# A change to a kernel

A Trainium2 kernel in raw Bass. Each change is traced through the code before it is run; then its result is given, and at the end why.

## The inputs

From the reference program:

~~~python
D_MODEL = 1024
BATCH = 1
SEQ = 512
DEPTH = 1
N_META = 16
BLOCK_Q = 128
RMS_EPS = 1e-6
MLA_HEADS = 16
MLA_Q_RANK = 256
MLA_KV_RANK = 128
MLA_NOPE_DIM = 64
MLA_ROPE_DIM = 32
MLA_V_DIM = 64
MLA_WIDTH = MLA_HEADS * MLA_V_DIM
MLA_SCALE = 1.0 / math.sqrt(MLA_NOPE_DIM + MLA_ROPE_DIM)
ROPE_THETA = 10000.0
FOX_HEADS = 16
FOX_HEAD_DIM = 64
FOX_WIDTH = FOX_HEADS * FOX_HEAD_DIM
FOX_SCALE = 1.0 / math.sqrt(FOX_HEAD_DIM)
IN_SPLITS = (MLA_Q_RANK, MLA_KV_RANK, MLA_ROPE_DIM, MLA_WIDTH,
             FOX_WIDTH, FOX_WIDTH, FOX_WIDTH, FOX_HEADS, FOX_WIDTH,
             D_MODEL, D_MODEL)
IN_WIDTH = sum(IN_SPLITS)
DEPTH_2 = 2
EPS = 1e-6
CONV_WIDTH = 3
A_HEADS = 8
A_HEAD_DIM = 64
A_WIDTH = A_HEADS * A_HEAD_DIM
POOL_WINDOWS = (2, 4, 8, 16)
B_GROUPS = len(POOL_WINDOWS)
B_GROUP_DIM = 128
B_WIDTH = B_GROUPS * B_GROUP_DIM
EVEN_IN = 3 * A_WIDTH + B_WIDTH
EVEN_MIX = A_WIDTH + B_WIDTH
CHUNK = 128
C_HEADS = 8
C_HEAD_DIM = 128
C_WIDTH = C_HEADS * C_HEAD_DIM
def setup_inputs(seed=0):
    out = dict(first_inputs(seed))
    for name, value in second_inputs(seed + 1).items():
        if name != "x":
            out[name + "_2"] = value
    return out
def setup_inputs(seed=0):
    import zlib
    import numpy as np
    out = dict(_drawn_inputs(seed))
    spreads = {}
    factors = {'sgu_norm_2': 4.754, 'b_spatial_2': 3.314, 'b_conv_ffn_2': 6.063}
    for name, (base, spread) in spreads.items():
        noise = np.random.default_rng([zlib.crc32(name.encode()), seed]).standard_normal(out[name].shape)
        drawn = base * np.exp(spread * noise) if base else spread * noise
        out[name] = __import__('jax').numpy.asarray(drawn.astype(out[name].dtype))
    for name, factor in factors.items():
        out[name] = (out[name] * factor).astype(out[name].dtype)
    return out
~~~

## The kernel

This version passes the check below. Parts that the changes do not touch are left out, as marked.

~~~python
from contextlib import ExitStack
import math
import numpy as np
import concourse.bass as bass
from concourse import mybir
F32 = mybir.dt.float32
F32R = mybir.dt.float32r
BF16 = mybir.dt.bfloat16
ACT = mybir.ActivationFunctionType
ALU = mybir.AluOpType
AX = mybir.AxisListType
P = 128
D = 1024
KT = D // P
SEQ = 512
META = 16
LEN = SEQ + META
HALF = LEN // 2
NQ = SEQ // P
EPS = 1e-6
# ... lines 21 to 26 left out
MLA_SCALE = 1.0 / math.sqrt(NOPE + ROPE)
# ... lines 28 to 30 left out
W_CQ = 0
W_CKV = W_CQ + Q_RANK
W_KPE = W_CKV + KV_RANK
W_ZM = W_KPE + ROPE
W_FQ = W_ZM + D
W_FK = W_FQ + D
W_FV = W_FK + D
W_F = W_FV + D
W_ZF = W_F + HEADS
W_GA = W_ZF + D
W_GB = W_GA + D
GROUPS = 4
DFF = 2816
FT = DFF // P
# ... lines 45 to 47 left out
VEC_ROWS = (("pre_g", 8), ("q_g", 2), ("kv_g", 1), ("post_g", 8), ("mix_g", 16), ("ffn_g", 16),
            ("pool_scale", 4), ("sgu_g", 8), ("conv_a", 12), ("final_g", 8))
FFN_ROWS = 4 * FT
# ... lines 51 to 54 left out
def vec_column(name, k=0):
    at = 0
    for n, rows in VEC_ROWS:
# ... lines 58 to 61 left out
N_VEC = sum(r for _, r in VEC_ROWS)
def plan_units():
    kinds, first = [], {}
    def phase(name, *ks):
        first[name] = len(kinds)
        kinds.extend(ks)
# ... lines 68 to 86 left out
KINDS, FIRST = plan_units()
def hybrid_blocks_kernel(nc, a, rope_t, consts, out):
    forget_dram = nc.dram_tensor("forget_rows", [HEADS, 2, LEN], F32, kind="Internal").ap()
    with ExitStack() as ctx:
# ... lines 91 to 93 left out
        def sem(name):
            if name not in sems:
                sems[name] = ctx.enter_context(nc.semaphore(name))
            return sems[name]
        ps = ctx.enter_context(nc.psum_tensor("ps", [P, 8 * 512], F32))
        def bank(b, lo=0, hi=512, rows=slice(0, P)):
            return ps[rows, b * 512 + lo:b * 512 + hi]
# ... lines 101 to 105 left out
        tmp = sb("tmp", [P, 5120])
# ... lines 107 to 110 left out
        vec = sb("vec", [P, N_VEC + 2 * FFN_ROWS])
        st = sb("stats", [P, 64])
        ident = cst[:, 0:128]
# ... lines 114 to 136 left out
        vs_r, at = view(ra, at, NQ, 2, D)
        ws_r = [view(ra, at + 2 * D * t, 2, D)[0] for t in range(NQ - 1)] + [view(ra, (KT - 2) * 2 * SEQ, 2, D)[0]]
        a_r, _ = view(ra, 0, FT, 2, SEQ)
        prob, at = view(tmp, 0, 2, LEN)
        v_f, _ = view(tmp, at, 1, LEN)
        rot, at = view(tmp, at, 1, SEQ)
        rt, at = view(tmp, at, 1, SEQ)
        prob_m, at = view(tmp, at, NQ, P)
        rope_s, at = view(tmp, at, 2, LEN)
        rbc, at = view(tmp, 0, 1, SEQ)
        acc, at = view(tmp, at, 1, SEQ)
        sq, at = view(tmp, at, 2, SEQ)
        rest = at
        sig, _ = view(tmp, rest, 4, SEQ)
        gpad, at = view(tmp, rest, 2, 516)
        cnv, at = view(tmp, at, 2, SEQ)
        hid, at = view(tmp, at, 1, SEQ)
        cpad, at = view(tmp, rest, 1, 516)
        ecv, at = view(tmp, at, 1, SEQ)
        zpad, at = view(tmp, at, 3, 8 + SEQ)
        wst, at = view(tmp, rest, 1, D)
        bbc, at = view(tmp, at, 1, D)
        odt, at = view(tmp, at, 2, SEQ)
        y_out = [tmp[:, lo:lo + D] for lo in (rest, rest + D, rest + 2 * D, 0)]
        x_again = [tmp[:, rest + D * b:rest + D * (b + 1)] for b in (2, 0, 1, 2)]
        y_bufs = [odt[:, 0, :], odt[:, 1, :], wst[:, 0, 0:SEQ], wst[:, 0, SEQ:D]]
        h = big[:, 0:KT, :]
        m2 = big[:, KT:16, :]
        ssx, rsx = st[:, 0:5], st[:, 5:10]
# ... lines 166 to 169 left out
        sd = st[:, 58:63]
        cqd, cqr = st[:, 10:14], st[:, 14:18]
        HI, LO = 0, 1
        PASSES = ((HI, HI), (HI, LO), (LO, HI))
        def vcol(name, k=0):
            c = vec_column(name) + k
            return vec[:, c:c + 1] if isinstance(k, int) else vec[:, bass.ds(c, 1)]
        def ffn_vec(layer, row, f):
            c = N_VEC + layer * FFN_ROWS + row * FT + f
            return vec[:, c:c + 1] if isinstance(f, int) else vec[:, bass.ds(c, 1)]
# ... lines 180 to 192 left out
        def w_load(sp, c, parts, i=0, k=0):
            if c >= 2 or k:
                sp.wait_ge(sem("w_lo"), num(c, i, k) - 1)
            for dst, src in parts:
                sp.dma_start(dst(raw[:, c % 2, :]), src).then_inc(sem(f"w_load{c % 2}"), 16)
# ... lines 198 to 218 left out
        def w_hi(act, c, i=0, k=0, kind=None):
# ... lines 220 to 223 left out
            act.wait_ge(sem(f"w_load{c % 2}"), 32 * (c // 2 + 1) + (i * (32 * half) if k else 0))
            if c >= 2:
                act.wait_ge(sem("w_used"), num(c, i, k) - 1)
            pieces = split_pairs(kind, raw[:, c % 2, :], wsp[:, c % 2, HI, :])
            for n, (src, dst) in enumerate(pieces):
                ins = act.copy(dst, src)
            ins.then_inc(sem("w_hi"), 1)
        def w_lo(dve, c, i=0, k=0, kind=None):
# ... lines 232 to 234 left out
            dve.wait_ge(sem("w_hi"), num(c, i, k) + 1)
# ... lines 236 to 240 left out
        def w_ready(pe, c, i=0, k=0):
            pe.wait_ge(sem("w_lo"), num(c, i, k) + 1)
        def w_tile(c, part, k, width=P):
            return wsp[:, c % 2, part, k * P:k * P + width]
        def panel(dram, col, rows=KT, row0=0):
            halves = [(rows // 2, rows), (0, rows // 2)]
            out_ = []
            for lo, hi in halves:
                src = dram[(row0 + lo) * P:(row0 + hi) * P, bass.ds(col, P)] if not isinstance(col, int) \
                    else dram[(row0 + lo) * P:(row0 + hi) * P, col:col + P]
                out_.append((lambda r, lo=lo, hi=hi: r[:, lo * P:hi * P].rearrange("p (k n) -> p k n", k=hi - lo),
                             src.rearrange("(k p) n -> p k n", p=P)))
            return out_
        def product(pe, out_ap, c, moving, ks=range(KT), start=True, stop=True, n0=0, ready=None):
            last = None
            total = [(k, ws, ms) for k in ks for ws, ms in PASSES]
            for n, (k, ws, ms) in enumerate(total):
                if ready and n % len(PASSES) == 0:
                    ready(k)
                last = pe.matmul(out_ap, w_tile(c, ws, k - n0), moving(k, ms),
                                 start=start and n == 0, stop=stop and n == len(total) - 1,
                                 skip_group_check=True)
            return last
        def u_real(k, part):
            return u[:, k, part, META:LEN]
        PRO = FIRST["pro"]
# ... lines 267 to 272 stand in the diff
        ksq = bigf[:, 0:3 * LEN].rearrange("p (t n) -> p t n", t=3)
        dg = bigf[:, 4 * LEN:5 * LEN]
        ckv_n = bigf[:, 3 * LEN:4 * LEN]
        kn = bigf[:, 5 * LEN:7 * LEN].rearrange("p (t n) -> p t n", t=2)
# ... lines 277 to 279 left out
        junk2 = bigf[:, 6 * D + 6 * P:7 * D + 6 * P]
# ... lines 281 to 285 left out
        def dma_x(sp):
            for t in range(NQ):
                sp.dma_start(nat[:, t, :], a["x"][0, t * P:(t + 1) * P, :]).then_inc(sem(f"x_in{t}"), 16)
                if t == 0:
# ... lines 290 to 297 stand in the diff
                       "final_g": a["final_norm_2"].rearrange("(a n) -> a n", a=1)}[name]
                sp.dma_start(stage[rows:rows + n, 0, :], src.rearrange("a (k p) -> (a k) p", p=P)) \
                    .then_inc(sem("vec_in"), 16)
                rows += n
            for layer in range(2):
                sp.dma_start(stage[0:3 * FT, 1 + layer, :],
                             a["conv_ffn_2"][layer].rearrange("a (k p) -> (a k) p", p=P)).then_inc(sem("vec_in"), 16)
                sp.dma_start(stage[3 * FT:4 * FT, 1 + layer, :],
                             a["b_conv_ffn_2"][layer:layer + 1].rearrange("a (k p) -> (a k) p", p=P)) \
                    .then_inc(sem("vec_in"), 16)
        def dma_rope(sp):
            sp.dma_start(fbias, a["fox_forget_b"].rearrange("a h -> h a"), allow_slow_non_contiguous=True) \
                .then_inc(sem("rope_in"), 16)
# ... lines 311 to 347 stand in the diff
                act.activation(u[:, k, HI, META:LEN], bank(k), ACT.Copy, scale=vcol("pre_g", k)) \
                    .then_inc(sem("u_hi"), 1)
                if k == 5:
                    w_hi(act, PRO + 1)
            act.copy(ident_b[:], ident).then_inc(sem("cst_r"), 1)
            act.copy(mask_b[:], cst[:, 128:256]).then_inc(sem("cst_r"), 1)
            w_hi(act, PRO + 2)
# ... lines 355 to 357 left out
            act.activation(fe, fe, ACT.Exp, scale=-1.0).then_inc(sem("f_act"), 1)
            act.wait_ge(sem("f_act"), 2)
            act.activation(fe, fe, ACT.Ln, bias=1.0).then_inc(sem("f_act"), 1)
            w_hi(act, PRO + 3)
            act.activation(ksq[:, 0, 0:SEQ], bank(2), ACT.Square).then_inc(sem("c_sq"), 1)
# ... lines 363 to 367 left out
            act.activation(cqr[:, 0:1], rsx[:, 0:1], ACT.Sqrt)
            act.wait_ge(sem("w_used"), PRO + 3)
            act.activation(ksq[:, 1, 0:SEQ], bank(3), ACT.Square).then_inc(sem("c_sq"), 1)
            w_hi(act, PRO + 4)
# ... lines 372 to 374 left out
            act.activation(cqd, bank(6, 0, NQ), ACT.Sqrt, scale=1.0 / (Q_RANK * MLA_SCALE ** 2),
                           bias=EPS / MLA_SCALE ** 2).then_inc(sem("c_sd"), 1)
# ... lines 377 to 381 left out
            act.wait_ge(sem("w_used"), PRO + 4)
            for half in range(2):
                ins = act.activation(ksq[:, 2, half * HALF:(half + 1) * HALF], bank(4 + half, 0, HALF), ACT.Square)
            ins.then_inc(sem("c_sq"), 1)
            w_hi(act, PRO + 5)
            act.wait_ge(sem("c_sum"), 2)
            act.activation(sd, bank(7, 0, 5), ACT.Sqrt, scale=1.0 / KV_RANK, bias=EPS).then_inc(sem("c_sd"), 1)
# ... lines 389 to 394 left out
        def pool_prologue(pool):
            pool.memset(ones[:], 1.0).then_inc(sem("ones"), 1)
            pool.memset(v_t.bitcast(F32), 0.0)
            pool.memset(v_m.bitcast(F32), 0.0).then_inc(sem("pads"), 1)
            pool.wait_ge(sem("pads"), 1)
            for n, rows in enumerate((q_t, k_t, q_t, k_t)):
                pool.memset(rows[64:96, 1 + 2 * (n // 2)].bitcast(F32), 0.0).then_inc(sem("rope_pads"), 1)
# ... lines 402 to 408 stand in the diff
                if c == PRO + 4:
                    pool_forget(pool)
# ... lines 411 to 420 stand in the diff
                dve.reciprocal(rsx[rows, t:t + 1], sd[rows, t:t + 1]).then_inc(sem("x_rs"), 1)
                dve.wait_ge(sem("x_rs"), n + 1)
# ... lines 423 to 440 stand in the diff
            dve.tensor_tensor(u[:, :, LO, 0:META], mt, u[:, :, HI, 0:META], ALU.subtract).then_inc(sem("u_lo"), 1)
            for k in range(KT):
                dve.wait_ge(sem("u_hi"), k + 2)
                dve.scalar_tensor_tensor(out=u[:, k, LO, META:LEN], in0=bank(k), scalar=vcol("pre_g", k),
                                         in1=u[:, k, HI, META:LEN], op0=ALU.mult, op1=ALU.subtract) \
                    .then_inc(sem("u_lo"), 1)
            halves = [(b, slice(half * HALF, (half + 1) * HALF)) for half, b in enumerate((0, 1))]
            dve.wait_ge(sem("w_used"), PRO + 1)
            dve.wait_ge(sem("rope_in"), 48)
            for b, cols in halves:
                ins = dve.tensor_scalar(fx[:, cols], bank(b, 0, HALF, rows=slice(0, HEADS)), fbias, None, ALU.add)
            ins.then_inc(sem("f_x"), 1)
            for s in range(2):
                for b, cols in halves:
                    ins = dve.tensor_tensor(kro[64:96, s, cols], bank(b, 0, HALF, rows=slice(32 + 32 * s, 64 + 32 * s)),
                                            rope_s[64:96, s, cols], ALU.mult)
            ins.then_inc(sem("kpe_t"), 1)
            dve.wait_ge(sem("kpe_t"), 1)
# ... lines 459 to 464 stand in the diff
            dve.wait_ge(sem("f_dve"), 1)
            dve.wait_ge(sem("ones"), 1)
            dve.tensor_tensor_scan(fx, ones[0:HEADS, 0:1].to_broadcast([HEADS, LEN]), fm, 0.0, ALU.mult, ALU.add) \
                .then_inc(sem("f_dve"), 1)
# ... lines 469 to 476 left out
            dve.tensor_tensor(dg[:, 0:SEQ].rearrange("p (t n) -> p t n", t=NQ),
                              ident.rearrange("p (a n) -> p a n", a=1).to_broadcast([P, NQ, P]),
                              cqr.rearrange("p (t a) -> p t a", a=1).to_broadcast([P, NQ, P]), ALU.mult) \
                .then_inc(sem("c_dg"), 1)
# ... lines 481 to 486 stand in the diff
            for t in range(2):
                dve.wait_ge(sem("c_hi"), 1 + t)
                dve.tensor_tensor(cq_r[:, t, LO, :], kn[:, t, 0:SEQ], cq_r[:, t, HI, :], ALU.subtract) \
                    .then_inc(sem("c_lo"), 1)
            dve.wait_ge(sem("c_sd"), 2)
            dve.reciprocal(rsx, sd).then_inc(sem("c_rs"), 1)
            dve.wait_ge(sem("c_rs"), 2)
            dve.tensor_tensor(dg[:, 0:SEQ].rearrange("p (t n) -> p t n", t=NQ),
                              ident.rearrange("p (a n) -> p a n", a=1).to_broadcast([P, NQ, P]),
                              rsx[:, 0:NQ].rearrange("p (t a) -> p t a", a=1).to_broadcast([P, NQ, P]), ALU.mult)
            dve.tensor_scalar(dg[:, SEQ:LEN], ident[:, P - META:P], rsx[:, 4:5], None, ALU.mult) \
                .then_inc(sem("c_dg"), 1)
            dve.wait_ge(sem("c_rb"), 2)
            for half in range(2):
                cols = slice(half * HALF, (half + 1) * HALF)
                ins = dve.scalar_tensor_tensor(out=ckv_n[:, cols], in0=bank(4 + half, 0, HALF), scalar=vcol("kv_g"),
                                               in1=ksq[:, 2, cols], op0=ALU.mult, op1=ALU.mult)
            ins.then_inc(sem("c_n"), 1)
# ... lines 505 to 547 stand in the diff
            pe.wait_ge(sem("c_sq"), 2)
            for t in range(NQ):
                for k in range(2):
                    ins = pe.matmul(bank(6, t, t + 1), ksq[:, k, t * P:(t + 1) * P], ones[:, 0:1],
                                    start=k == 0, stop=k == 1)
# ... lines 553 to 558 stand in the diff
            pe.wait_ge(sem("c_rb"), 1)
            for t in range(5):
                lo = t * P if t < NQ else LEN - P
                ins = pe.matmul(bank(7, t, t + 1), ksq[:, 2, lo:lo + P], ones[:, 0:1], start=True, stop=True)
# ... lines 563 to 575 left out
        def scored(b):
            i = b % NQ
            if i < NQ - 1:
                return bank(B_S + i % 2, 0, META + n_real(b))
            return ps[:, B_S * 512:(B_S + 2) * 512].rearrange("p (a n) -> p a n", a=2)[:, :, 0:HALF]
        def probs(b):
            i = b % NQ
            if i < NQ - 1:
                return prob[:, b % 2, 0:META + n_real(b)]
# ... lines 585 to 587 left out
        def pe_scores(pe, pr, b, fox, par, turn):
# ... lines 589 to 612 left out
            if i < NQ - 1:
                n = META + n_real(b)
                for m, (qs, ks) in enumerate(PASSES):
                    pe.matmul(bank(B_S + i % 2, 0, n), q_i[qs], k_t[rows, slot, ks, 0:n], start=m == 0, stop=False,
# ... lines 617 to 619 left out
            else:
                for half in range(2):
                    for m, (qs, ks) in enumerate(PASSES):
                        pe.matmul(bank(B_S + half, 0, HALF), q_i[qs], k_t[rows, slot, ks, half * HALF:(half + 1) * HALF],
# ... lines 624 to 627 left out
        def pe_transposes(pe, pr, b):
# ... lines 629 to 631 left out
            for j in range(b % NQ + 1):
                ins = pe.transpose(bank(B_T, j * P, (j + 1) * P),
                                   prob[:, b % 2, META + j * P:META + (j + 1) * P], ident)
            ins.then_inc(sem("transposed"), 1)
        def pe_transposes_meta(pe, pr):
            pe.wait_ge(sem("pm_copied"), 8 * pr + 8)
            for i in range(NQ):
                ins = pe.transpose(bank(B_S + 1, i * P, (i + 1) * P), prob_m[:, i, :], ident)
# ... lines 640 to 642 left out
        def pe_values(pe, pr, par, hh, blocks=range(NQ)):
# ... lines 644 to 648 left out
            for j in blocks:
                for n, (vs, pp) in enumerate(PASSES):
# ... lines 651 to 653 left out
            if hh == 1:
                pe.wait_ge(sem("pm_split"), pr + 1)
                for n, (vs, pp) in enumerate(PASSES):
# ... lines 657 to 659 left out
        def mla_q(pe, b, c, tile):
            for n, (k, ws, ms) in enumerate([(k, ws, ms) for k in range(2) for ws, ms in PASSES]):
                g = 2 * k + tile
                ins = pe.matmul(bank(b), wsp[:, c % 2, ws, g * P:(g + 1) * P], cq_r[:, k, ms, :],
# ... lines 664 to 667 left out
        def products_mla(pe, s, c, kk=0, i=0):
            later = not (isinstance(s, int) and s == 0)
            qkv, zm, zf = mla_units(s, c)
            def k_and_meta():
                if later:
                    w_ready(pe, qkv, i, kk)
# ... lines 674 to 679 left out
                for n, (ws, ms) in enumerate(PASSES):
                    for half in range(2):
                        pe.matmul(bank(2 + half, 0, HALF), wk[ws], ckv_r[:, ms, half * HALF:(half + 1) * HALF],
                                  start=n == 0, stop=n == 2)
                for n, (ws, ms) in enumerate(PASSES):
                    ins = pe.matmul(bank(B_META, V_META, V_META + P), ckv_r[:, ms, 0:P], wv[ws],
                                    start=n == 0, stop=n == 2)
                ins.then_inc(sem("k_done"), 1)
            def q_rope():
                if not later:
                    w_ready(pe, qkv)
# ... lines 691 to 695 left out
            def v():
                pe.wait_ge(sem("rotating"), s + 1)
                wv = [wsp[:, qkv % 2, part, 640:768] for part in range(2)]
                for t in range(NQ):
                    for n, (ws, ms) in enumerate(PASSES):
                        ins = pe.matmul(bank(1, t * P, (t + 1) * P), ckv_r[:, ms, META + t * P:META + (t + 1) * P],
                                        wv[ws], start=n == 0, stop=n == 2)
                ins.then_inc(sem("w_used"), 1)
            def z(b, c, ks):
                if ks[0] == 0:
                    w_ready(pe, c, i, kk)
# ... lines 707 to 710 left out
                ins = product(pe, bank(b), c, u_real, ks, start=ks[0] == 0, stop=ks[-1] == KT - 1)
                if ks[-1] == KT - 1:
                    ins.then_inc(sem("w_used"), 1)
            def z_mla(*ks):
                z(2, zm, ks)
            def z_fox(*ks):
                z(0, zf, ks)
# ... lines 718 to 729 left out
        def products_fox(pe, s, c, kk=0, i=0):
            def feature(j, k):
                if k == 0:
                    w_ready(pe, c + j, i, kk)
# ... lines 734 to 743 left out
                if j == 0:
                    ins = product(pe, bank(1), c, u_real, (k,), start=k == 0, stop=k == KT - 1)
                else:
                    banks = ((0, 3), (2, 1))[j - 1]
                    for n, (ws, ms) in enumerate(PASSES):
                        for half, b in enumerate(banks):
                            ins = pe.matmul(bank(b, 0, HALF), w_tile(c + j, ws, k),
                                            u[:, k, ms, half * HALF:(half + 1) * HALF],
# ... lines 752 to 754 left out
                    ins.then_inc(sem("w_used"), 1)
# ... lines 756 to 759 left out
        def products_gates(pe):
            def part(b):
                j, q = divmod(b, 4)
                if q == 0:
                    w_ready(pe, MIX + j)
                if b == 0:
                    pe.wait_ge(sem("k_split"), STEPS)
                ins = product(pe, bank(j), MIX + j, u_real, (2 * q, 2 * q + 1), start=q == 0, stop=q == 3)
                if q == 3:
                    ins.then_inc(sem("w_used"), 1)
            return [lambda b=b: part(b) for b in range(8)]
        def fox_v_transposes(pe, s):
            pe.wait_ge(sem("v_copied"), s - PAIRS + 1)
            for t in range(NQ):
                pe.transpose(bank(2, t * P, (t + 1) * P), v_f[:, 0, META + t * P:META + (t + 1) * P], ident)
            pe.transpose(bank(B_META, V_META, V_META + P, rows=slice(0, META)), v_f[:, 0, 0:META], ident) \
# ... lines 776 to 799 left out
        def act_exp(act, pr, b):
# ... lines 801 to 804 left out
            act.activation(probs(b), scored(b), ACT.Exp, bias=neg[:, b:b + 1], accum_out=rs[:, b:b + 1]) \
# ... lines 806 to 820 left out
            act.wait_ge(sem("w_used"), num(c, i, kk) + 1)
# ... lines 822 to 829 left out
        def k_pieces(gemm, par):
            slot = 2 * par
            banks = (2, 3) if gemm == "mla" else (0, 3)
            return [(bank(b, 0, HALF, rows=slice(64 * hh, 64 * hh + 64)), k_t[0:HD, slot + hh],
                     slice(half * HALF, (half + 1) * HALF)) for half, b in enumerate(banks) for hh in range(2)]
        def v_pieces(part, gemm, par):
# ... lines 836 to 838 left out
            for hh in range(2):
                out_.append((bank(B_META, V_META + 64 * hh, V_META + 64 * hh + 64, rows=slice(0, META)),
                             v_m[32 * hh:32 * hh + META, par, part, 64 * hh:64 * hh + 64]))
# ... lines 842 to 845 left out
        def act_q(act, s, c, gemm, par, kk=0, i=0):
# ... lines 847 to 849 left out
                act.wait_ge(sem("w_used"), num(c, i, kk) + 1)
            old_scores_done(act, s)
            for src, dst in q_pieces(gemm, par):
                ins = act.copy(dst[:, HI, :], src) if gemm == "mla" else \
                    act.activation(dst[:, HI, :], src, ACT.Copy, scale=FOX_SCALE)
# ... lines 855 to 866 left out
                act.wait_ge(sem("w_used"), num(c + 1, i, kk) + 1)
# ... lines 868 to 872 left out
            act.wait_ge(sem("w_used"), num(c + 2, i, kk) + 1)
# ... lines 874 to 885 left out
                act.wait_ge(sem("w_used"), num(mla_units(s, c)[0], i, kk) + 1)
# ... lines 887 to 893 left out
        O_ORDER = EARLY_O + tuple(t for t in range(16) if t not in EARLY_O)
# ... lines 895 to 904 left out
        def act_first(act, c, nxt):
            act_z(act, 0, 6, c)
            w_hi(act, c + 2)
# ... lines 908 to 911 left out
            w_hi(act, nxt)
            act_z(act, PAIRS, 7, c + 2)
        def act_step(act, s, attn, gemm, par, c, kk=0, i=0, nxt=None):
# ... lines 915 to 918 left out
            for b in range(8):
                act_exp(act, pr, b)
                if gemm == "gates":
                    if b in (0, 5):
                        w_hi(act, MIX + (1 if b == 0 else 2))
# ... lines 924 to 1211 left out
        def pe_mix(pe):
            def body(n, first, last):
                for j in range(2 if first else 0, 4):
# ... lines 1215 to 1223 left out
                    ks = [t for t in O_ORDER if t < KT] if first and j == 2 else range(KT)
                    product(pe, bank(j), c, moving, ks, ready=ready).then_inc(sem("w_used"), 1)
            loop(pe, KT, body)
        def act_mix(act):
            act.wait_ge(sem("gated"), STEPS)
            o_split_hi(act, O_ORDER[len(EARLY_O):])
            def body(n, first, last):
                for j in range(2):
                    act.wait_ge(sem("w_used"), MIX + j + 1 + 4 * n)
# ... lines 1233 to 1237 left out
                if last:
                    for k in range(KT - 1):
                        act.wait_ge(sem("mixed"), k + 1)
                        act.copy(u[:, k, HI, META:LEN], h[:, k, :]).then_inc(sem("mr_hi"), 1)
                act.wait_ge(sem("w_used"), MIX + 3 + 4 * n)
                w_hi(act, MIX + 4, n, 4, "full")
                act.wait_ge(sem("w_used"), MIX + 4 + 4 * n)
                w_hi(act, MIX + 5, n, 4, "full")
                if last:
                    act.wait_ge(sem("mixed"), KT)
                    act.copy(u[:, KT - 1, HI, META:LEN], h[:, KT - 1, :]).then_inc(sem("mr_hi"), 1)
# ... lines 1249 to 1254 left out
        def dve_mix(dve):
            dve.wait_ge(sem("w_lo"), MIX + 4)
            o_split_lo(dve, O_ORDER[len(EARLY_O):])
            def body(n, first, last):
# ... lines 1259 to 1265 left out
                    dve.wait_ge(sem("w_used"), MIX + j + 3 + 4 * n)
# ... lines 1267 to 1273 left out
                dve.tensor_tensor(dst, s2, s3, ALU.add).then_inc(sem("mixed"), 1)
# ... lines 1275 to 1297 left out
                            .then_inc(sem("w_used"), 1)
# ... lines 1299 to 1305 left out
                                .then_inc(sem("w_used"), 1)
# ... lines 1307 to 1310 left out
        def load_residual(sp, name, dram, after_first=None):
# ... lines 1312 to 1324 left out
        def act_residual(act, name, gain, tag):
            c0, per = FIRST[name], res_units(name)
            def body(i, first, last):
                for j in range(2):
                    for m in range(per):
                        c = c0 + per * j + m
                        act.wait_ge(sem("w_used"), num(c, i, 2 * per) + 1)
# ... lines 1332 to 1341 left out
                    if gain:
                        hn = h[:, idx(n), :]
                        dst = u[:, n, HI, META:LEN] if isinstance(n, int) else u[:, bass.ds(n, 1), HI, META:LEN]
                        act.activation(dst, hn, ACT.Copy, scale=vcol(*gain_at(gain, n))).then_inc(sem("hs_hi"), 1)
                    sqj = sq[:, j, :] if isinstance(n, int) else sq[:, j:j + 1, :]
                    act.activation(sqj, h[:, idx(n), :], ACT.Square).then_inc(sem("squared"), 1)
# ... lines 1348 to 1350 left out
        def dve_residual(dve, name, gain, tag):
            c0, per = FIRST[name], res_units(name)
            def body(i, first, last):
                for j in range(2):
# ... lines 1355 to 1361 left out
                    dve.wait_ge(sem("w_used"), num(c0 + per * j + per - 1, i, 2 * per) + 1)
                    hn = h[:, idx(n), :]
                    b = bank(j) if isinstance(n, int) else bank(j).rearrange("p (a n) -> p a n", a=1)
                    dve.tensor_tensor(hn, b, hn, ALU.add).then_inc(sem("h_tile"), 1)
# ... lines 1366 to 1411 left out
        def act_stats(act, tag, bc=True, tok=False):
            act.wait_ge(sem("summed"), norms_done(tag))
            if tok:
                act.activation(sstok, bank(6, 0, NQ), ACT.Sqrt, scale=1.0 / D, bias=EPS).then_inc(sem("rms_tok"), 1)
            if bc:
                act.activation(rbc[:, 0, :], bank(7), ACT.Sqrt, scale=1.0 / D, bias=EPS).then_inc(sem("rms"), 1)
# ... lines 1418 to 1435 left out
        def pe_out(pe):
            for n in range(KT):
# ... lines 1438 to 1443 left out
                        .then_inc(sem("w_used"), 1)
                else:
                    product(pe, bank(n % 4), OUT + n, u_real, range(KT - 1), stop=False)
                    pe_token_sums(pe, "out", 6, False)
                    product(pe, bank(n % 4), OUT + n, u_real, (KT - 1,), start=False).then_inc(sem("w_used"), 1)
# ... lines 1449 to 1462 left out
        def act_out(act):
            act.activation(rtok[:, 0:1], ones[:, 0:1], ACT.Sqrt)
            for n in range(KT):
                act.wait_ge(sem("w_used"), OUT + n + 1)
                if n >= 2:
                    act.wait_ge(sem("acc_done"), n - 1)
                act.activation(sq[:, n % 2, :], bank(n % 4), ACT.Square).then_inc(sem("squared"), 1)
# ... lines 1470 to 1476 left out
            act.activation(sstok, bank(6, 0, NQ), ACT.Sqrt, scale=1.0 / D, bias=EPS).then_inc(sem("rms"), 1)
# ... lines 1478 to 1480 left out
            for n in range(KT):
# ... lines 1482 to 1486 left out
                act.activation(sq[:, n % 2, :], h[:, n, :], ACT.Square).then_inc(sem("squared"), 1)
        POOL_SCALED = (1, 3, 5)
        def dve_out(dve):
# ... lines 1490 to 1501 left out
            def scale(n):
                scaled[n] = len(scaled) + 1
                dve.tensor_tensor(m2[:, n, :], m2[:, n, :], bank(7), ALU.mult).then_inc(sem("res"), 1)
            def add(n):
# ... lines 1506 to 1509 left out
                dve.scalar_tensor_tensor(out=h[:, n, :], in0=m2[:, n, :], scalar=vcol("post_g", n),
                                         in1=h[:, n, :], op0=ALU.mult, op1=ALU.add).then_inc(sem("h_tile"), 1)
# ... lines 1512 to 1558 left out
        def pe_even(pe):
# ... lines 1560 to 1567 left out
                        ins.then_inc(sem("w_used"), 1)
# ... lines 1569 to 1576 left out
            product(pe, bank(2), EZ + 2, u_real, range(4, KT), start=False).then_inc(sem("w_used"), 1)
            w_ready(pe, EZ + 3)
            product(pe, bank(3), EZ + 3, u_real).then_inc(sem("w_used"), 1)
            for g in range(GROUPS):
                for j in range(3):
# ... lines 1582 to 1587 left out
                    product(pe, bank(4 + j), conv_unit(g) + j, u_real).then_inc(sem("w_used"), 1)
# ... lines 1589 to 1596 left out
        def act_even(act):
# ... lines 1598 to 1612 left out
            act.activation(sstok, bank(6, 0, NQ), ACT.Sqrt, scale=1.0 / D, bias=EPS).then_inc(sem("rms"), 1)
# ... lines 1614 to 1636 left out
                    act.wait_ge(sem("w_used"), POOL + 1)
# ... lines 1638 to 1663 left out
                dve.wait_ge(sem("w_used"), EZ + g + 1)
# ... lines 1665 to 1686 left out
                dve.wait_ge(sem("w_used"), conv_unit(g) + 1)
# ... lines 1688 to 1692 left out
                dve.wait_ge(sem("w_used"), conv_unit(g) + 2)
# ... lines 1694 to 1701 left out
                dve.wait_ge(sem("w_used"), conv_unit(g) + 3)
# ... lines 1703 to 1765 left out
        def pe_ffn(pe, layer, tag):
            c0 = FIRST[("ffn", layer)]
            def body(i, first, last):
                for j in range(4):
# ... lines 1770 to 1772 left out
                    if not first:
                        f = 2 * i + j // 2
                        pe.wait_ge(sem("ffn_g_read" if j % 2 == 0 else "ffn_a_done"), FT * layer + f - 1)
                    product(pe, bank(j), c0 + j, u_real, ready=h_ready(pe, tag) if first and j == 0 else None) \
                        .then_inc(sem("w_used"), 1)
# ... lines 1778 to 1780 left out
        def act_ffn(act, layer, tag):
            c0 = FIRST[("ffn", layer)]
            act_stats(act, tag)
            act.wait_ge(sem("ffn_gz"), layer + 1)
            def body(i, first, last):
                for j in range(2):
                    f = 2 * i + j
                    c = c0 + 2 * j
                    act.wait_ge(sem("w_used"), num(c, i, 4) + 1)
                    w_hi(act, c + 2 + i * 4) if last and j else w_hi(act, c + 2, i, 4, "full")
                    act.wait_ge(sem("ffn_g_read"), FT * layer + f + 1)
                    if not first:
                        act.wait_ge(sem("ffn_a_done"), FT * layer + f - 1)
                    act.activation(cnv[:, j, :], gpad[:, j, 0:SEQ], ACT.Copy, scale=ffn_vec(layer, 0, f)) \
                        .then_inc(sem("ffn_tap"), 1)
                    act.wait_ge(sem("ffn_conv"), 2 * FT * layer + 2 * f + 2)
                    act.activation(cnv[:, j, :], cnv[:, j, :], ACT.Silu, bias=ffn_vec(layer, 3, f)) \
                        .then_inc(sem("ffn_silu"), 1)
                    act.wait_ge(sem("w_used"), num(c + 1, i, 4) + 1)
                    w_hi(act, c + 3 + i * 4) if last and j else w_hi(act, c + 3, i, 4, "full")
                    act.wait_ge(sem("ffn_a_done"), FT * layer + f + 1)
# ... lines 1802 to 1804 left out
        def pool_ffn(pool, layer, tag):
            pool.wait_ge(sem("rbc"), norms_done(tag))
            def body(i, first, last):
                for j in range(2):
                    pool.wait_ge(sem("ffn_silu"), FT * layer + 2 * i + j + 1)
# ... lines 1810 to 1812 left out
        def dve_ffn(dve, layer, tag):
# ... lines 1814 to 1816 left out
            def body(i, first, last):
                for j in range(2):
                    f = 2 * i + j
                    c = c0 + 2 * j
                    dve.wait_ge(sem("w_used"), num(c, i, 4) + 1)
                    if not first:
                        dve.wait_ge(sem("ffn_conv"), 2 * FT * layer + 2 * f - 2)
# ... lines 1824 to 1826 left out
                    dve.wait_ge(sem("ffn_tap"), FT * layer + f + 1)
                    for tap in (1, 2):
                        dve.scalar_tensor_tensor(out=cnv[:, j, :], in0=gpad[:, j, tap:tap + SEQ],
                                                 scalar=ffn_vec(layer, tap, f), in1=cnv[:, j, :],
                                                 op0=ALU.mult, op1=ALU.add).then_inc(sem("ffn_conv"), 1)
                        if tap == 1:
                            dve.wait_ge(sem("ffn_conv"), 2 * FT * layer + 2 * f + 1)
                    w_lo(dve, c + 3 + i * 4) if last and j else w_lo(dve, c + 3, i, 4, "full")
                    dve.wait_ge(sem("ffn_scaled"), FT * layer + f + 1)
                    dve.wait_ge(sem("w_used"), num(c + 1, i, 4) + 1)
                    if not (first and j == 0):
                        dve.wait_ge(sem("ffn_a_lo"), FT * layer + f)
                    dve.tensor_tensor(hid[:, 0, :], bank(2 * j + 1), cnv[:, j, :], ALU.mult) \
                        .then_inc(sem("ffn_a_done"), 1)
                    dve.wait_ge(sem("ffn_a_hi"), FT * layer + f + 1)
# ... lines 1842 to 1863 left out
        def pe_odd(pe):
# ... lines 1865 to 1883 left out
                ins.then_inc(sem("w_used"), 1)
# ... lines 1885 to 1891 left out
            def u_product(n):
                w_ready(pe, OU + n)
                pe.wait_ge(sem("ov_read"), n + 1) if n < 4 else pe.wait_ge(sem("ou_read"), n - 3)
                product(pe, bank(n % 4), OU + n, u_real).then_inc(sem("w_used"), 1)
# ... lines 1896 to 1912 left out
        def act_odd(act):
            act_stats(act, "down0", bc=True, tok=True)
            for m in range(2 * KT):
                act.wait_ge(sem("w_used"), OV + m + 1)
                w_hi(act, OV + m + 2)
                for n in V_CHUNKS.get(m, ()):
# ... lines 1919 to 1924 left out
                    act.activation(v, bank(4 * half + t), ACT.Gelu, scale=rtok[:, t:t + 1]).then_inc(sem("ov_read"), 1)
# ... lines 1926 to 1929 left out
                    act.activation(sq[:, 0, :], v, ACT.Square, accum_out=ssv_part[:, n:n + 1]).then_inc(sem("sqv"), 1)
                if m == 10:
                    act.wait_ge(sem("ssv"), 1)
                    act.activation(ssv, ssv, ACT.Sqrt, scale=1.0 / D, bias=EPS).then_inc(sem("sdv"), 1)
# ... lines 1934 to 1949 left out
        def dve_odd(dve):
# ... lines 1951 to 1959 left out
            for m in range(1, 2 * KT):
# ... lines 1961 to 1966 left out
                if m == 10:
                    dve.wait_ge(sem("sqv"), 2 * NQ)
                    dve.tensor_tensor(ssv, ssv_part[:, 0:4], ssv_part[:, 4:8], ALU.add).then_inc(sem("ssv"), 1)
# ... lines 1970 to 1980 left out
                    dve.wait_ge(sem("w_used"), OU + n + 1)
                    dve.tensor_tensor(m2[:, n, :], bank(n % 4), rbc[:, 0, :], ALU.mult).then_inc(sem("ou_read"), 1)
            for hd in range(C_HEADS):
# ... lines 1984 to 1990 left out
                dve.scalar_tensor_tensor(out=y.rearrange("p (t n) -> p t n", t=NQ),
# ... lines 1992 to 1994 left out
                                         op0=ALU.mult, op1=ALU.add).then_inc(sem("gate"), 1)
# ... lines 1996 to 2050 left out
        def act_final(act):
            act.wait_ge(sem("summed"), norms_done("down1"))
            act.activation(sstok, bank(0, 0, NQ), ACT.Sqrt, scale=1.0 / D, bias=EPS).then_inc(sem("rms_tok"), 1)
# ... lines 2054 to 2156 left out
def constant_tables():
    i = np.arange(P)
    ident = np.eye(P, dtype=np.float32)
# ... lines 2160 to 2185 left out
~~~

## The check

Each version is built for the chip and then run in the instruction-level simulator with its race detector on. The run must end, and the outputs must be finite and agree with the reference within bounds. A version can fail by a data race, a semaphore race, a deadlock, NaN or inf, wrong values, a read of memory that it has not written, or a refusal by the build. The simulator fills memory that was never written with NaN and refuses most reads of bytes that still belong to an earlier tile.

## Change 1, to the kernel above

~~~diff
--- before.py
+++ after.py
@@ -267,6 +267,7 @@
         nat = big.rearrange("p a b -> p (a b)")[:, 0:5 * D].rearrange("p (t d) -> p t d", t=5)
         junk = big.rearrange("p a b -> p (a b)")[:, 5 * D:6 * D]
         stage = tmp[:, 0:3 * P].rearrange("p (s n) -> p s n", s=3)
+        stage_g = tmp[0:KT, 3 * P:4 * P]
         w_in = a["w_in"][0]
         bigf = big.rearrange("p a b -> p (a b)")
         mt = bigf[:, 6 * D + 5 * P:6 * D + 6 * P].rearrange("p (k n) -> p k n", k=KT)
@@ -290,8 +291,8 @@
                     sp.dma_start(cst[:], consts).then_inc(sem("cst_in"), 16)
         def dma_vectors(sp):
             rows = 0
-            for name, n in VEC_ROWS:
-                src = {"pre_g": a["pre_norm_g"], "q_g": a["mla_q_norm_g"], "kv_g": a["mla_kv_norm_g"],
+            for name, n in VEC_ROWS[1:]:
+                src = {"q_g": a["mla_q_norm_g"], "kv_g": a["mla_kv_norm_g"],
                        "post_g": a["post_norm_g"], "mix_g": a["norm_mix_2"], "ffn_g": a["norm_ffn_2"],
                        "pool_scale": a["pool_scale_2"], "sgu_g": a["sgu_norm_2"],
                        "conv_a": a["conv_a_2"][0],
@@ -311,37 +312,41 @@
             for rows in (64, 96):
                 sp.dma_start(rope_s[rows:rows + 32, :, :], rope_t.rearrange("(s p) n -> p s n", s=2)) \
                     .then_inc(sem("rope_in"), 16)
-        N_VEC_DMA = 16 * (len(VEC_ROWS) + 4)
+        N_VEC_DMA = 16 * (len(VEC_ROWS) + 3)
         def load_prologue(sp):
             dma_x(sp)
             w_load(sp, PRO, [
                 (lambda r, at_=at_, n=n: r[:, 0:UNIT].rearrange("p (k n) -> p k n", k=KT)[:, :, at_:at_ + n],
                  w_in[:, col:col + n].rearrange("(k p) n -> p k n", p=P))
                 for at_, n, col in ((0, HEADS, W_F), (32, ROPE, W_KPE))])
+            w_load(sp, PRO + 1, panel(w_in, W_CQ))
             dma_vectors(sp)
-            w_load(sp, PRO + 1, panel(w_in, W_CQ))
-            sp.wait_ge(sem("vec_tr"), 1)
             dma_rope(sp)
             w_load(sp, PRO + 2, panel(w_in, W_CQ + P))
             w_load(sp, PRO + 3, panel(w_in, W_CKV))
         def act_prologue(act):
             act.dma_start(nat[0:META, 4, :], a["meta_tokens"]).then_inc(sem("meta_in"), 16)
+            act.dma_start(stage_g, a["pre_norm_g"].rearrange("a (k p) -> (a k) p", p=P)).then_inc(sem("cst_in"), 16)
             act.wait_ge(sem("x_ms"), 1)
             act.activation(cqd[:, 0:1], cqr[:, 0:1], ACT.Sqrt)
-            for t in range(NQ):
+            act.wait_ge(sem("meta_in"), 16)
+            act.activation(junk[0:META, :], nat[0:META, 4, :], ACT.Square, accum_out=ssx[0:META, 4:5]) \
+                .then_inc(sem("x_ss"), 1)
+            act.wait_ge(sem("x_ss"), 1)
+            act.activation(sd[0:META, 4:5], ssx[0:META, 4:5], ACT.Sqrt, scale=1.0 / D, bias=EPS) \
+                .then_inc(sem("x_sd"), 1)
+            for n, t in enumerate((0, 1, 3)):
                 act.wait_ge(sem(f"x_in{t}"), 16)
-                if t:
-                    act.wait_ge(sem("x_ss"), t)
                 act.activation(junk, nat[:, t, :], ACT.Square, accum_out=ssx[:, t:t + 1]).then_inc(sem("x_ss"), 1)
-                if t == 0:
+                if t == 3:
                     act.wait_ge(sem("x_ms"), 2)
-                    act.activation(sd[0:META, 4:5], ssx[0:META, 4:5], ACT.Sqrt, scale=1.0 / D, bias=EPS) \
+                    act.activation(sd[:, 2:3], ssx[:, 2:3], ACT.Sqrt, scale=1.0 / D, bias=EPS) \
                         .then_inc(sem("x_sd"), 1)
-                act.wait_ge(sem("x_ss"), t + 1)
+                act.wait_ge(sem("x_ss"), n + 2)
                 act.activation(sd[:, t:t + 1], ssx[:, t:t + 1], ACT.Sqrt, scale=1.0 / D, bias=EPS) \
                     .then_inc(sem("x_sd"), 1)
             w_hi(act, PRO)
-            act.wait_ge(sem("meta_t"), 2)
+            act.wait_ge(sem("meta_t"), 3)
             act.copy(u[:, :, HI, 0:META], mt).then_inc(sem("u_hi"), 1)
             for k in range(KT):
                 act.wait_ge(sem("x_tr"), k + 1)
@@ -402,7 +407,6 @@
                 pool.wait_ge(sem("rope_pads"), n + 1)
             pool.wait_ge(sem("x_sc"), 5)
             w_lo(pool, PRO)
-            pool.wait_ge(sem("vec"), 1)
             pool.memset(prob_m, 0.0).then_inc(sem("pads"), 1)
             for c in range(PRO + 1, PRO + 6):
                 w_lo(pool, c)
@@ -411,10 +415,6 @@
         def dve_prologue(dve):
             dve.memset(st[:, 0:18], 1.0).then_inc(sem("x_ms"), 1)
             dve.wait_ge(sem("x_ms"), 1)
-            dve.wait_ge(sem("meta_in"), 16)
-            dve.tensor_tensor_reduce(out=junk2[0:META, :], in0=nat[0:META, 4, :], in1=nat[0:META, 4, :], scale=1.0,
-                                     scalar=0.0, op0=ALU.mult, op1=ALU.add, accum_out=ssx[0:META, 4:5]) \
-                .then_inc(sem("x_ms"), 1)
             def normalise(n, t):
                 rows = slice(0, P if t < NQ else META)
                 dve.wait_ge(sem("x_sd"), n + 1)
@@ -423,18 +423,18 @@
                 dve.tensor_scalar(nat[rows, t, :], nat[rows, t, :], rsx[rows, t:t + 1], None, ALU.mult) \
                     .then_inc(sem("x_sc"), 1)
             normalise(0, NQ)
+            dve.wait_ge(sem("meta_t"), 1)
+            dve.tensor_copy(vec[:, 0:KT], bank(7, 384, 384 + KT)).then_inc(sem("vec"), 1)
             normalise(1, 0)
-            dve.wait_ge(sem("vec_tr"), 1)
-            dve.tensor_copy(vec[:, 0:N_VEC], bank(7, 0, N_VEC))
-            for layer in range(2):
-                ins = dve.tensor_copy(vec[:, N_VEC + layer * FFN_ROWS:N_VEC + (layer + 1) * FFN_ROWS],
-                                      bank(7, 128 * (layer + 1), 128 * (layer + 1) + FFN_ROWS))
-            ins.then_inc(sem("vec"), 1)
             dve.wait_ge(sem("vec"), 1)
-            dve.wait_ge(sem("meta_t"), 1)
+            dve.wait_ge(sem("meta_t"), 2)
             gains = vec[:, 0:KT].rearrange("p (k a) -> p k a", a=1).to_broadcast([P, KT, META])
-            dve.tensor_tensor(mt, bank(6, 0, KT * META).rearrange("p (k n) -> p k n", k=KT), gains, ALU.mult) \
+            dve.tensor_tensor(mt, bank(6, 384, 512).rearrange("p (k n) -> p k n", k=KT), gains, ALU.mult) \
                 .then_inc(sem("meta_t"), 1)
+            dve.wait_ge(sem("x_in2"), 16)
+            dve.tensor_tensor_reduce(out=junk2, in0=nat[:, 2, :], in1=nat[:, 2, :], scale=1.0,
+                                     scalar=0.0, op0=ALU.mult, op1=ALU.add, accum_out=ssx[:, 2:3]) \
+                .then_inc(sem("x_ms"), 1)
             for t in range(1, NQ):
                 normalise(t + 1, t)
             dve.wait_ge(sem("u_hi"), 1)
@@ -459,6 +459,12 @@
             for hh in range(2):
                 ins = dve.tensor_tensor(kro[pe_rows(hh), 2, :], kro[64:96, 0, :], kro[64:96, 1, :], ALU.add)
             ins.then_inc(sem("kpe_rot"), 1)
+            dve.wait_ge(sem("vec_tr"), 1)
+            dve.tensor_copy(vec[:, KT:N_VEC], bank(7, 0, N_VEC - KT))
+            for layer in range(2):
+                ins = dve.tensor_copy(vec[:, N_VEC + layer * FFN_ROWS:N_VEC + (layer + 1) * FFN_ROWS],
+                                      bank(7, 128 * (layer + 1), 128 * (layer + 1) + FFN_ROWS))
+            ins.then_inc(sem("vec"), 1)
             dve.wait_ge(sem("f_act"), 3)
             dve.scalar_tensor_tensor(out=fm, in0=fx, scalar=0.0, in1=fe, op0=ALU.min, op1=ALU.subtract) \
                 .then_inc(sem("f_dve"), 1)
@@ -481,6 +487,7 @@
             dve.wait_ge(sem("forget_hi"), 1)
             dve.tensor_tensor(forget_r[:, LO, :], fx, forget_r[:, HI, :], ALU.subtract).then_inc(sem("forget_lo"), 1)
             dve.wait_ge(sem("c_rb"), 1)
+            dve.wait_ge(sem("vec"), 2)
             for t in range(2):
                 dve.scalar_tensor_tensor(out=kn[:, t, 0:SEQ], in0=bank(2 + t), scalar=vcol("q_g", t),
                                          in1=ksq[:, 0, 0:SEQ], op0=ALU.mult, op1=ALU.mult).then_inc(sem("c_n"), 1)
@@ -505,43 +512,53 @@
             dve.wait_ge(sem("c_hi"), 3)
             dve.tensor_tensor(ckv_r[:, LO, :], ckv_n, ckv_r[:, HI, :], ALU.subtract).then_inc(sem("c_lo"), 1)
         def pe_prologue(pe):
-            pe.wait_ge(sem("cst_in"), 16)
-            pe.wait_ge(sem("vec_in"), N_VEC_DMA)
-            pe.transpose(bank(7, 0, N_VEC), stage[0:N_VEC, 0, :], ident[0:N_VEC, 0:N_VEC])
-            for layer in range(2):
-                ins = pe.transpose(bank(7, 128 * (layer + 1), 128 * (layer + 1) + FFN_ROWS),
-                                   stage[0:FFN_ROWS, 1 + layer, :], ident[0:FFN_ROWS, 0:FFN_ROWS])
-            ins.then_inc(sem("vec_tr"), 1)
+            pe.wait_ge(sem("cst_in"), 32)
+            pe.transpose(bank(7, 384, 384 + KT), stage_g, ident[0:KT, 0:KT]).then_inc(sem("meta_t"), 1)
             pe.wait_ge(sem("x_sc"), 1)
             for k in range(KT):
-                ins = pe.transpose(bank(6, k * META, (k + 1) * META), nat[0:META, 4, k * P:(k + 1) * P],
+                ins = pe.transpose(bank(6, 384 + k * META, 384 + (k + 1) * META), nat[0:META, 4, k * P:(k + 1) * P],
                                    ident[0:META, 0:META])
             ins.then_inc(sem("meta_t"), 1)
             for t in range(NQ):
                 pe.wait_ge(sem("x_sc"), t + 2)
                 for k in range(KT):
-                    if t == 0 and k == 6:
-                        pe.wait_ge(sem("meta_t"), 2)
+                    if t == NQ - 1 and k == 6:
+                        pe.wait_ge(sem("meta_t"), 3)
                     ins = pe.transpose(bank(k, t * P, (t + 1) * P), nat[:, t, k * P:(k + 1) * P], ident)
                     if t == NQ - 1:
                         ins.then_inc(sem("x_tr"), 1)
-            def halves(c, banks, ks, width=P):
+            def vectors():
+                pe.wait_ge(sem("vec_in"), N_VEC_DMA)
+                n = N_VEC - KT
+                pe.transpose(bank(7, 0, n), stage[0:n, 0, :], ident[0:n, 0:n])
+                for layer in range(2):
+                    ins = pe.transpose(bank(7, 128 * (layer + 1), 128 * (layer + 1) + FFN_ROWS),
+                                       stage[0:FFN_ROWS, 1 + layer, :], ident[0:FFN_ROWS, 0:FFN_ROWS])
+                ins.then_inc(sem("vec_tr"), 1)
+            def halves(c, banks, ks, width=P, passes=(0, 1, 2)):
                 for k in ks:
-                    for n, (ws, ms) in enumerate(PASSES):
+                    for n in passes:
+                        ws, ms = PASSES[n]
                         for half, b in enumerate(banks):
                             ins = pe.matmul(bank(b, 0, HALF, rows=slice(0, width)), w_tile(c, ws, k, width),
                                             u[:, k, ms, half * HALF:(half + 1) * HALF],
                                             start=k == 0 and n == 0, stop=k == KT - 1 and n == 2,
                                             skip_group_check=True)
                 return ins
-            w_ready(pe, PRO)
+            pe.wait_ge(sem("w_hi"), PRO + 1)
             for k in range(KT):
                 pe.wait_ge(sem("u_lo"), max(k, 1) + 2)
-                ins = halves(PRO, (0, 1), (k,), 96)
-            ins.then_inc(sem("w_used"), 1)
-            for t in range(2):
-                w_ready(pe, PRO + 1 + t)
-                product(pe, bank(2 + t), PRO + 1 + t, u_real).then_inc(sem("w_used"), 1)
+                halves(PRO, (0, 1), (k,), 96, (0, 1))
+                if k == 4:
+                    w_ready(pe, PRO)
+                if k >= 4:
+                    halves(PRO, (0, 1), (2 * k - 8, 2 * k - 7), 96, (2,)) if k < KT - 1 else None
+            halves(PRO, (0, 1), (6, 7), 96, (2,)).then_inc(sem("w_used"), 1)
+            w_ready(pe, PRO + 1)
+            product(pe, bank(2), PRO + 1, u_real).then_inc(sem("w_used"), 1)
+            vectors()
+            w_ready(pe, PRO + 2)
+            product(pe, bank(3), PRO + 2, u_real).then_inc(sem("w_used"), 1)
             w_ready(pe, PRO + 3)
             halves(PRO + 3, (4, 5), range(3))
             pe.wait_ge(sem("ones"), 1)
@@ -553,6 +570,7 @@
             ins.then_inc(sem("c_sum"), 1)
             halves(PRO + 3, (4, 5), range(3, KT)).then_inc(sem("w_used"), 1)
             pe.wait_ge(sem("c_dg"), 1)
+            pe.wait_ge(sem("vec"), 2)
             pe.matmul(bank(7), ones[:], dg[:, 0:SEQ], start=True, stop=True).then_inc(sem("c_bc"), 1)
         def pe_ckv_sums(pe):
             pe.wait_ge(sem("c_sq"), 3)
~~~

### Trace

1. Hunks in order.
- New `stage_g = tmp[0:KT, 3*P:4*P]`: rows 0-7, columns 384-511.
- `dma_vectors` drops `pre_g`. `N_VEC_DMA` becomes 16*(10+3) = 208.
- `load_prologue` moves `w_load(PRO+1)` up and drops `wait vec_tr` before `dma_rope`.
- `act_prologue` loads `stage_g` on `cst_in`, squares meta itself, loops t = 0, 1, 3, takes `sd[:, 2:3]` after `x_ms` 2, and waits `meta_t` 3.
- Pool drops `wait vec 1`.
- DVE drops the meta reduce, copies 8 gains from `bank(7, 384, 392)`, reads meta from `bank(6, 384, 512)`, and reduces t = 2 into `junk2`.
- DVE's vector copy moves after `kpe_rot`, and `wait vec 2` precedes `kn`.
- PE transposes gains and meta at columns 384 and up, moves its `meta_t` wait to t = 3, adds `vectors()`, and splits the passes of `halves`. `wait vec 2` precedes the `bank(7)` broadcast.

2. Vector rows. The sum of `VEC_ROWS` is 8+2+1+8+16+16+4+8+12+8 = 83, so 75 remain in `stage` rows 0-74. They transpose to bank 7 columns 0-74 and land in `vec[:, 8:83]`, where `vec_column("q_g")` = 8 finds them. DMA count: 9 + 2*2 = 13, and 13*16 = 208. The counts match.

3. `stage_g` and `cst_in`. SP adds 16 for `cst`, ACT's queue adds 16 for the gains, and `pe.wait_ge(sem("cst_in"), 32)` needs both. Any lower wait in omitted lines cannot be judged. The transpose takes an [8,128] input and `ident[0:8,0:8]` and writes [128,8]; those shapes are legal.

4. Does `tmp` get overwritten before `vectors()` reads it? `prob` spans 0-1055, `rot` starts at 1056, `rt` at 1568, `prob_m` covers 2080-2591 and `rope_s` 2592-3647. The Pool memset and rope loads therefore miss `stage` (0-383) and `stage_g` (384-511), so the removed waits protected none of these ranges. The definition of `fbias` is left out. Printed writers of `prob` belong to attention.

5. ACT/DVE statistics. `x_ss` counts only ACT: meta 1, t=0 2, t=1 3, t=3 4. The waits 1, then n+2 = 2, 3, 4 agree, and 1, 2 and 3 also order the reuse of `junk`. `x_sd` runs meta 1, t=0 2, t=1 3, t=2 4, t=3 5; `normalise(n,t)` waits n+1, giving NQ:1, 0:2, 1:3, 2:4, 3:5. Correct columns.

6. t = 2. DVE waits `x_in2` 16, writes `ssx[:, 2:3]`, and raises `x_ms` to 2. ACT waits that value before reading it. The later scaling of `nat[:, 2, :]` sits behind `x_sd` 4. `junk2` is 6912-7935, after `mt` at 6784-6911 and inside `big`'s 8192. ACT cannot block DVE on the way: the reduce needs `x_sd` 2, which ACT raises in its first trip. No cycle.

7. `meta_t`. PE makes 1 (gains) and 2 (meta), and DVE makes 3 after waiting 2. DVE waits 1 and 2, ACT and PE wait 3. Each threshold has one possible last increment. ACT's `pre_g` read follows 3, hence `vec` 1.

8. Weight passes. `PASSES` 0 and 1 both use weight part HI, so `wait w_hi PRO+1` suffices. At k=4 `w_ready(PRO)` comes before pass 2. Pass 2 covers (0,1), (2,3), (4,5) at k = 4, 5, 6 and (6,7) after the loop: all eight once. `start` stays at k=0, n=0 and `stop` at k=7, n=2. Before the first write of banks 0 and 1, `u_lo` 3 means both tiles were read.

9. `vectors()` against waits. PE reaches it after `u_lo` 9, so bank 7 has been read by then. `vec_tr` needs only PRO, PRO+1 and the DMAs, while DVE waits for it after `kpe_rot`, which needs `w_used` PRO+1 and the now unblocked rope loads. No cycle; the broadcast into bank 7 then waits `vec` 2, as does `kn`.

10. Bank 7 early. The gains copy reads 384-391. PE's t=0, k=7 write to 0-127 needs `x_sc` 2, raised by a DVE instruction behind the copy on DVE's strict FIFO. t=3, k=7 writes 384-511 only past `meta_t` 3. Are both covered? The second clearly is; the first rests on DVE's order, with `normalise`'s semaphore waits between.

11. Bank 6 is different. After `normalise(1, 0)` raises `x_sc` to 2, DVE runs
`dve.tensor_tensor(mt, bank(6, 384, 512)...)`.
The same `x_sc` 2 releases PE's t=0 trip, whose k=6 writes `bank(6, 0, 128)`. The old line `if t == 0 and k == 6: pe.wait_ge(sem("meta_t"), 2)` held that write until DVE was done. The new test is `t == NQ - 1`, so at t=0 nothing holds it; at t=1 `x_sc` 3 follows DVE's read in program order.

12. Do separate columns save it? Bytes are disjoint: 0-127 against 384-511. The Trainium skill's "PSUM — Partial Sum Buffer" says a TensorE write and a VectorE read on one bank and quadrant at once collide even at disjoint columns, and that guarding must be by bank and quadrant. Both touch all 128 partitions of bank 6.

13. Could timing separate them? PE does six transposes (k=0..5) first, while DVE's two waits are already met or nearly so; the read is short and probably ends first. That is likelihood, not an edge: no semaphore from the `mt` instruction reaches PE before t=3. A check by actual overlap might see nothing; a check by ordering sees an unordered bank access.

14. Weighing: counts, shapes, weight passes and deadlock edges close. The only open place is bank 6, DVE's `mt` read against PE's t=0, k=6 transpose. The forecast is a PSUM bank race, with substantial chance of a pass if only bytes or real overlap are judged.

Verdict before the run: it fails with a data race (chance of passing: 46 in 100).

### Result

The version failed with a data race.

~~~text
PsumBankConflict: PSUM bank conflict (core 0): PE WRITE(ps) and the earlier DVE READ(ps) both use PSUM bank 6, partitions 0-31, and nothing orders them: the earlier instruction is DVE instruction #7 and engine PE is only synchronized with DVE instructions through #6.
Prior Instruction I-4396 : DVE TensorTensor wait:S[meta_t]>=2 out=[dt.float32@big_set+6784:[[8192, 128], [1, 128]]] in=[dt.float32@ps_set+3456:[[4096, 128], [1, 128]], dt.float32@vec_set:[[259, 128], [1, 8], [0, 16]]] op=AluOpType.mult  update:S[meta_t]++1
Current Instruction I-6849 :  PE Matmult out=[dt.float32@ps_set+3072:[[4096, 128], [1, 128]]] in=[dt.float32@cst_set:[[400, 128], [1, 128]], dt.float32@big_set+768:[[8192, 128], [1, 128]]] start_tensor_calc=True stop_tensor_calc=True is_transpose=True tile_size=(128, 128) tile_position=(0, 0) 
~~~

## Trying a fix

Step 11 found it: DVE instruction #7 is the `mt` read at bank 6 offset 3456, and PE's write at 3072 is t=0, k=6, synchronized only through #6. The moved test set it off; PE must again wait for `meta_t` 3 before that write.

~~~diff
--- before.py
+++ after.py
@@ -523,5 +523,5 @@
                 pe.wait_ge(sem("x_sc"), t + 2)
                 for k in range(KT):
-                    if t == NQ - 1 and k == 6:
+                    if t == 0 and k == 6:
                         pe.wait_ge(sem("meta_t"), 3)
                     ins = pe.transpose(bank(k, t * P, (t + 1) * P), nat[:, t, k * P:(k + 1) * P], ident)
~~~

`meta_t` 3 is raised by the `mt` read itself, so every write of bank 6 from t=0 on follows it, and bank 7's gains copy precedes it on DVE. No cycle arises: that read needs only `vec` 1 and `meta_t` 2, both past before PE waits. The risk is a second fault behind the first, likely in `tmp` or `fbias` placements on left-out lines, now that several waits are gone. A pass is more likely. Chance of passing: 77 in 100.

The patched version passed the check.

The run confirms that `mt`'s `meta_t` 3 before PE's t=0, k=6 write orders bank 6; it shows nothing of a chip, since the patched version was not run on one. The patch cures the fault. It gives up the delay of this wait to t=3, so PE's t=0 transposes at k=6 and k=7 cannot overlap the read; those from t=1 on already followed it through `x_sc` 3. The forecast's worry over `tmp` and `fbias` rested on left-out lines; no second fault appeared. No hunk was tested alone.

## Why change 1 failed

The deciding rule, from the message and the Trainium skill's "PSUM — Partial Sum Buffer" page, is that engines must be ordered by bank and quadrant, not by address. Before the change, `if t == 0 and k == 6:` with `meta_t` 2 kept PE out of bank 6 until DVE had finished. By that page an actual overlap on a chip raises `PSUM_COLLISION` and damages reads.

The trace in hindsight. The forecast was right. Step 11 decided it by asking what `x_sc` 2 releases and finding `mt` after it on DVE; step 12 supplied the bank rule that makes disjoint columns irrelevant.

The result settles the doubt of steps 13 and 14: the checker reports a missing order, whether or not the two accesses would meet in time. "Through #6" also supports step 10, since the gains copy is DVE instruction #4. Step 13's timing was a guess, and step 4 rested partly on the omitted `fbias` definition.

To carry over. When a wait that guards a PSUM bank is moved to a later trip, even where the columns no longer overlap, check every access that another engine makes to that bank and quadrant before the wait's new place. Either the read must be ordered after that access, or the other engine must by then have waited for a semaphore value raised by the read or by something ordered after it.
